# A change to a kernel

A Trainium2 kernel in raw Bass. Each change is traced through the code before it is run; then its result is given, and at the end why.

## The inputs

From the reference program:

~~~python
D_MODEL = 1024
BATCH = 1
SEQ = 512
DEPTH = 1
D_CONV = D_MODEL
CONV_WIDTH = 3
MLA_HEADS = 8
QK_NOPE = 128
QK_ROPE = 64
V_HEAD = 128
Q_LORA = 256
KV_LORA = 128
ROPE_THETA = 10000.0
Q_BLOCK = 128
MEM_LEN = 256
MEM_HEADS = 4
MEM_HEAD_DIM = D_MODEL // MEM_HEADS
N_EXPERTS = 16
EXPERT_FF = 1024
CAPACITY_FACTOR = 2
EPS = 1e-6
IN_COLS = 3 * D_CONV + Q_LORA + KV_LORA + QK_ROPE + 2 * D_MODEL
CHUNK = 64
N_META = 16
POOL_WIDTH = 512
POOL_GROUPS = 4
POOL_GROUP_DIM = POOL_WIDTH // POOL_GROUPS
POOL_WINDOWS = (2, 4, 8, 16)
GLA_HEADS = 4
GLA_DK = 64
GLA_DV = 128
GLA_KEY = GLA_HEADS * GLA_DK
GLA_VAL = GLA_HEADS * GLA_DV
GLA_GATE_RANK = 16
GLA_TAU = 16.0
D_FF = 4 * D_MODEL
IN_SIZES = (POOL_WIDTH, GLA_KEY, GLA_KEY, GLA_VAL, GLA_VAL, GLA_GATE_RANK, D_MODEL, D_MODEL)
N_IN = sum(IN_SIZES)
IN_SPLITS = [int(s) for s in np.cumsum(IN_SIZES)[:-1]]
_drawn_inputs = setup_inputs
def setup_inputs(seed=0):
    out = dict(first_inputs(seed))
    for name, value in second_inputs(seed + 1).items():
        if name != "x":
            out[name + "_2"] = value
    return out
def setup_inputs(seed=0):
    import zlib
    import numpy as np
    out = dict(_drawn_inputs(seed))
    spreads = {}
    factors = {'conv_b': 3.412,
     'q_norm_g': 8.0,
     'kv_norm_g': 8.0,
     'b_gate': 6.712,
     'norm_mem_g': 8.0,
     'norm_memkv_g': 8.0,
     'norm_moe_g': 3.392,
     'b_gate_2': 4.665,
     'gla_norm_2': 4.116}
    for name, (base, spread) in spreads.items():
        noise = np.random.default_rng([zlib.crc32(name.encode()), seed]).standard_normal(out[name].shape)
        drawn = base * np.exp(spread * noise) if base else spread * noise
        out[name] = __import__('jax').numpy.asarray(drawn.astype(out[name].dtype))
    for name, factor in factors.items():
        out[name] = (out[name] * factor).astype(out[name].dtype)
    return out
~~~

## The kernel

This version passes the check below. Parts that the changes do not touch are left out, as marked.

~~~python
from contextlib import ExitStack
import concourse.bass as bass
from concourse import mybir
import numpy as np
F32 = mybir.dt.float32
F32R = mybir.dt.float32r
I32 = mybir.dt.int32
ALU = mybir.AluOpType
ACT = mybir.ActivationFunctionType
AX_X = mybir.AxisListType.X
P = 128
D = 1024
KT = D // P
S = 512
TT = S // P
# ... lines 16 to 29 left out
META = 16
CHUNK = 64
LK = 64
TOK = META + S
LEVELS = 6
# ... lines 35 to 48 left out
STREAM = [("conv", 12), ("lat", 2), ("glog", 8), ("conv_out", 4), ("mla_out", 4), ("mix_out", 4),
          ("memkv", 8), ("memq", 4), ("mem_out", 4), ("zk", 1), ("zlr", 1),
          ("zq", 1), ("zv", 2), ("za", 2), ("zr", 2), ("zga", 4), ("pool_out", 2), ("zgb", 4),
          ("gla_out", 2), ("w_out", 4), ("ffn", 8 * NFF)]
U0 = {}
_at = 0
for _name, _n in STREAM:
    U0[_name] = _at
    _at += _n
EUNITS = 24
ESLOTS = 12
X_BASE = {"mem": 0, "moe": KT, "fin1": KT + KT * EPAIRS}
X_BASE["mix2"] = X_BASE["fin1"] + KT
X_BASE["ffn"] = X_BASE["mix2"] + KT
X_BASE["fin2"] = X_BASE["ffn"] + KT * NFF
NORMS = ["mix1", "mem", "moe", "fin1", "mix2", "ffn", "fin2"]
SPLIT_NORMS = ["mix1", "mem", "mix2", "ffn"]
HN_NORMS = ["mix1", "mem", "moe", "mix2", "ffn"]
# ... lines 67 to 74 stand in the diff
        self.sem, self.count, self.at, self.loop, self.off = sem, 0, {}, None, 0
        self.tile, self.banks = None, {}
    def mark(self, ins, label):
        ins.then_inc(self.sem, 1)
        self.banks[label] = self.tile
        if self.loop is None:
            self.count += 1
            self.at[label] = (self.count, None)
        else:
            self.off += 1
            self.at.setdefault(label, (self.off, self.loop))
# ... lines 86 to 95 left out
def build(nc, t, out, stop=None):
    with ExitStack() as ctx:
        base = 16512
        arena = ctx.enter_context(nc.sbuf_tensor("arena", [P, 53200], F32))
        def place(name, shape, dtype, offset):
            return nc.alloc_sbuf_tensor_at(name, shape, dtype, offset=offset)
# ... lines 102 to 112 left out
        ident = fixed("ident", [P, P])
# ... lines 114 to 116 left out
        sq_at = at[0]
        sq = fixed("sq", [P, 4, S])
        t_at = at[0]
        T = fixed("T", [P, 2, S])
# ... lines 121 to 131 left out
        de = fixed("de", [P, 2, 8])
        R = at[0]
        assert R + 108 * 1024 <= base + 53200 * 4, (R, base + 53200 * 4)
        K = 1024
# ... lines 136 to 187 left out
        YO = place("YO", [P, D], F32, sq_at)
        GA, GB = G1, G2
        PH_hi = place("PH_hi", [P, 4, S], F32R, R + 48 * K)
        PH_lo = place("PH_lo", [P, 4, S], F32R, R + 56 * K)
        b2 = [R + 64 * K]
        def second(name, shape, dtype=F32):
            h = place(name, shape, dtype, b2[0])
            b2[0] += int(np.prod(shape[1:])) * 4
            return h
        qt = T
        k2_at = b2[0]
        k2 = second("k2", [P, 2, TOK])
        B2 = second("B2", [P, 2, TOK])
        v2 = second("v2", [P, TT, 512])
        aa_at = b2[0]
        AA = second("AA", [P, 4, TOK])
        SR = second("SR", [P, 4, S])
        s2_at = b2[0]
        S2 = second("S2", [P, 2, 2 * TT, P])
        pmix = second("pmix", [P, 4, P])
        assert b2[0] <= R + 108 * K
        tmp2 = place("tmp2", [P, 2, TOK], F32, aa_at)
        FQ = place("FQ", [P, 2, S], F32, aa_at)
        FK = place("FK", [P, 2, S], F32, aa_at + 4 * K)
        QE = place("QE", [P, 2, S], F32, aa_at)
        KD = place("KD", [P, 2, TOK], F32, aa_at + 4 * K)
        ZB = place("ZB", [P, 2, TOK], F32, s2_at)
        reset = place("reset", [P, TOK], F32, s2_at + 4224)
        gate_up = place("gate_up", [META, 256], F32, s2_at + 4224 + 2112)
        win = place("win", [P, 2, TOK], F32, s2_at)
        lrt = place("lrt", [META, TOK], F32, std_at)
        meta_v = place("meta_v", [P, 4, META], F32, std_at + 2176)
        F = place("F", [P, 2, S], F32, sq_at)
        KDT = place("KDT", [P, TT, 256], F32, sq_at)
        lmask = place("lmask", [P, LEVELS + 1, P], F32, sq_at + 4 * K)
        KDM = place("KDM", [META, 256], F32, sq_at + 4 * K)
        VMT = place("VMT", [META, 512], F32, sq_at + 5 * K)
        ST = [place("ST0", [P, 8, P], F32, t_at), place("ST1", [P, 8, P], F32, std_at)]
        OG = place("OG", [P, 4, S], F32, R)
        OG_sq = place("OG_sq", [P, 4, S], F32, R + 8 * K)
        OG_std = place("OG_std", [P, 4, S], F32, R + 16 * K)
        OG_hi = place("OG_hi", [P, 4, S], F32R, k2_at)
        OG_lo = place("OG_lo", [P, 4, S], F32R, k2_at + 8 * K)
        FF_hi, FF_lo = (place("FF_hi", [P, KT, S], F32R, R + 32 * K),
                        place("FF_lo", [P, KT, S], F32R, R + 48 * K))
        assert k2_at + 16 * K <= aa_at
        bank = [ctx.enter_context(nc.psum_tensor(f"bank{i}", [P, S], F32)) for i in range(8)]
        def sem(name):
            return ctx.enter_context(nc.semaphore(name))
        consts_in = sem("consts_in")
        lmask_in = sem("lmask_in")
        x_in = [sem(f"x_in{i}") for i in range(4)]
        rope_in = sem("rope_in")
        ones_set = sem("ones_set")
        raw_in = [sem(f"raw_in{i}") for i in range(RAW)]
        kr_dup_in = sem("kr_dup_in")
        ew_in = [sem(f"ew_in{i}") for i in range(ESLOTS)]
        w_hi_ready = sem("w_hi_ready")
        w_lo_ready = sem("w_lo_ready")
# ... lines 247 to 324 left out
        b_ready = sem("b_ready")
# ... lines 326 to 332 left out
        qe_exp = sem("qe_exp")
        kd_sub = sem("kd_sub")
        kd_exp = sem("kd_exp")
        qe_ready = sem("qe_ready")
        kd_ready = sem("kd_ready")
        kdt_ready = sem("kdt_ready")
        st_ready = sem("st_ready")
        og_sq_ready = sem("og_sq_ready")
        og_std_ready = sem("og_std_ready")
        og_n_ready = sem("og_n_ready")
        og_hi_ready = sem("og_hi_ready")
# ... lines 344 to 358 left out
        marks = Marks(pe_done)
# ... lines 360 to 372 left out
        def _(pe):
            mark = marks.mark
            pending = [None] * NB
            n_tile = [0]
            def tile(free):
                b = n_tile[0] % NB
                n_tile[0] += 1
                if pending[b] is not None:
                    pe.wait_ge(*pending[b])
                pending[b] = free
                marks.tile = bank[b]
                return bank[b]
# ... lines 385 to 396 left out
            def dense_tiles(u, name, m0, n, rhs, free, kt=8, ready=None, u_label=None, count=2):
                w = unit(u, kt)
                for i in range(count):
                    o = tile(free(m0 + i))
                    for k in range(kt):
                        if ready is not None and i == 0 and m0 == 0:
                            pe.wait_ge(ready[0], ready[1] + k + 1)
                        ins = mm3(o[:, 0:n], [x[:, k, i * P:(i + 1) * P] for x in w],
                                  [x[:, k, 0:n] for x in rhs], k == 0, k == kt - 1)
                    mark(ins, (name, m0 + i))
                marks.at[("unit", u)] = marks.at[(name, m0 + count - 1)]
            def norm_sums(name):
# ... lines 409 to 412 left out
                pe.matmul(bank[4][:, :], ones[:, :], sq[:, 0, :], start=True, stop=False)
                pe.wait_ge(sq_ready, 8 * n + KT)
                mark(pe.matmul(bank[4][:, :], ones[:, :], sq[:, 1, :], start=False, stop=True), ("ss", n, KT - 1))
                marks.banks[("ss", n, KT - 1)] = bank[4]
            H = [H_hi, H_lo]
# ... lines 418 to 420 left out
            for k in range(KT):
                ins = pe.matmul(bank[5][:, 0:META], ones[:, :], meta_sq[:, k, :], start=(k == 0), stop=(k == KT - 1))
# ... lines 423 to 425 left out
            for i in range(4):
                u = U0["conv"] + 3 * i
                dense_tiles(u, "xc", 2 * i, S, H, lambda m: (xc_copied, m + 1), ready=ready0)
                dense_tiles(u + 1, "gc", 2 * i, S, H, lambda m: (conv_v_ready, m + 1))
                dense_tiles(u + 2, "gb", 2 * i, S, H, lambda m: (conv_c_ready, m + 1))
# ... lines 431 to 551 left out
            for h in range(MHEADS):
                if h + 1 < MHEADS:
                    mem_scores(h + 1)
                for j in range(2):
                    o = tile((mpt_1 if j else mpt_0, h + 1))
                    for i in range(TT):
                        pe.wait_ge(mp_ready, 4 * h + i + 1)
                        ins = pe.transpose(o[:, i * P:(i + 1) * P], mp[:, h % 2, i, j * P:(j + 1) * P], ident[:, :])
# ... lines 560 to 568 left out
            for i in range(4):
                dense_tiles(U0["mem_out"] + i, "mem_out", 2 * i, S, H, lambda m: (x_ready, 8 + m + 1),
# ... lines 571 to 574 left out
            for tt in range(TT):
                for k in range(KT):
                    if tt == 0:
                        pe.wait_ge(hn_ready, 16 + k + 1)
                    ins = pe.matmul(o[:, tt * EXPERTS:(tt + 1) * EXPERTS], HF[:, k, tt * P:(tt + 1) * P],
                                    w_router[:, k, :], start=(k == 0), stop=(k == KT - 1))
            mark(ins, "logits")
            for tt in range(TT):
                for dh in range(2):
                    o = tile((tk_ready, 2 * tt + dh + 1))
                    for i in range(4):
                        ins = pe.transpose(o[:, i * P:(i + 1) * P], HF[:, 4 * dh + i, tt * P:(tt + 1) * P], ident[:, :])
                    mark(ins, ("tk", tt, dh))
            pe.wait_ge(aff_ready, 1)
            o = tile((pos_t_ready, 1))
            for tt in range(TT):
                ins = pe.transpose(o[0:EXPERTS, tt * P:(tt + 1) * P], aff[:, tt, :], ident[:, :])
# ... lines 592 to 594 left out
            for tt in range(TT):
                ins = pe.transpose(o[:, tt * EXPERTS:(tt + 1) * EXPERTS], aff_t[:, tt * P:(tt + 1) * P],
                                   ident[0:EXPERTS, 0:EXPERTS])
            mark(ins, "pos")
            def gather(j):
                pe.wait_ge(oh_ready, j + 1)
                for g in range(2):
                    o = tile((xg_ready, 2 * j + (g + 1)))
                    for i in range(4):
                        c = slice((4 * g + i) * P, (4 * g + i + 1) * P)
                        for tt in range(TT):
                            ins = pe.matmul(o[:, i * P:(i + 1) * P], TK[:, tt, c], OH[:, tt, :],
                                            start=(tt == 0), stop=(tt == TT - 1))
# ... lines 608 to 610 left out
            for g in range(2):
                marks.at[("xg_first", g)] = marks.at.pop(("xg", g))
                marks.banks[("xg_first", g)] = marks.banks.pop(("xg", g))
            flush()
            def experts(it, last):
                o = tile((ot_ready, it + 1))
                pe.wait_ge(oh_ready, it + 1)
                for tt in range(TT):
                    ins = pe.transpose(o[:, tt * P:(tt + 1) * P], OH[:, tt, :], ident[:, :])
                mark(ins, "ot")
                o = tile((gs_ready, 2 * it + 2))
                for tt in range(TT):
                    ins = pe.matmul(o[:, 0:2], OH[:, tt, :], aff[:, tt, bass.ds(2 * it, 2)],
                                    start=(tt == 0), stop=(tt == TT - 1))
# ... lines 625 to 640 left out
                def at_turn(fh):
                    pe.wait_ge(a_ready, 2 * it + (fh + 1))
                    o = tile((at_ready, 2 * it + (fh + 1)))
                    for i in range(4):
                        ins = pe.transpose(o[:, i * P:(i + 1) * P], A[:, fh, i * P:(i + 1) * P], ident[:, :])
# ... lines 646 to 664 left out
            marks.start()
            with pe.Fori(0, EPAIRS - 1) as it:
                experts(it, False)
            marks.restart()
            experts(EPAIRS - 1, True)
            marks.end(EPAIRS)
# ... lines 671 to 673 left out
            def meta_tile(u, name, free, count=2):
# ... lines 675 to 681 left out
                marks.at[("unit", u)] = marks.at[name]
            def zfree(name):
                return lambda m: (z_copied, Z[f"{name}{m}"])
            dense_tiles(U0["zk"], "zk", 0, S, H, zfree("k"), ready=(h_lo_ready, 16))
            pe.wait_ge(meta_lo_ready, 1)
            meta_tile(U0["zk"], "km", "km")
            dense_tiles(U0["zlr"], "zlr", 0, S, H, lambda m: (z_copied, Z["lr"]), count=1)
            meta_tile(U0["zlr"], "lrm", "lrm", 1)
            dense_tiles(U0["zq"], "zq", 0, S, H, zfree("q"))
            pe.wait_ge(z_copied, Z["lrm"])
            pe.wait_ge(b2_in, 16 * N_B2)
            for i in range(2):
                o = tile((zb_ready, i + 1))
                mark(pe.matmul(o[:, :], gate_up[:, i * P:(i + 1) * P], lrt[:, META:TOK], start=True, stop=True), ("z", i))
# ... lines 696 to 700 left out
            for c in range(2):
                u = U0["zv"] + c
                w = unit(u)
                for j in range(2):
                    o = tile((z_copied, Z[f"v{2 * c + j}"]))
                    for i in range(2):
                        tt = 2 * j + i
                        for k in range(KT):
                            ins = mm3(o[:, i * UC:(i + 1) * UC], [x[:, k, tt * P:(tt + 1) * P] for x in H],
# ... lines 710 to 712 left out
            for c in range(2):
                dense_tiles(U0["za"] + c, "za", 2 * c, S, H, zfree("a"))
                meta_tile(U0["za"] + c, ("am", c), f"am{c}")
            for c in range(2):
                dense_tiles(U0["zr"] + c, "zr", 2 * c, S, H, zfree("r"))
            for g in range(4):
                pe.wait_ge(pool_ready, g + 1)
                o = tile((ph_lo_ready, g + 1))
                mark(pe.matmul(o[:, :], pmix[:, g, :], AA[:, g, META:TOK], start=True, stop=True), ("pmix", g))
            def level(l):
                if l < LEVELS:
                    pe.wait_ge(f_ready, l + 1)
                a, b, o0 = (FK, FQ, 0) if l < LEVELS else (k2, qt, META)
                for j in range(4):
                    if l:
                        pe.wait_ge(s_ready, 4 * (l - 1) + j + 1)
                    o = marks.tile = bank[4 + j]
                    r = slice((j % 2) * LK, (j % 2 + 1) * LK)
                    for i in range(4):
                        cp, hp = 2 * (j // 2) + i // 2, i % 2
                        ins = pe.matmul(o[:, i * P:(i + 1) * P], a[r, hp, o0 + cp * P:o0 + (cp + 1) * P],
                                        b[r, hp, cp * P:(cp + 1) * P], start=True, stop=True)
                    mark(ins, ("lev", l, j))
            for i in range(4):
                dense_tiles(U0["zga"] + i, "zga", 2 * i, S, H, zfree("ga"))
                level(i)
            for i in range(2):
# ... lines 740 to 767 stand in the diff
                r = slice(0, META) if c < 0 else slice((c % 2) * CHUNK, (c % 2 + 1) * CHUNK)
                for hp in range(2):
                    kk = KDM[r, hp * P:(hp + 1) * P] if c < 0 else KDT[r, c // 2, hp * P:(hp + 1) * P]
                    vv = VMT[r, hp * 256:(hp + 1) * 256] if c < 0 else v2[r, c // 2, hp * 256:(hp + 1) * 256]
                    ins = pe.matmul(o[:, hp * 256:(hp + 1) * 256], kk, vv, start=True, stop=True)
# ... lines 773 to 793 stand in the diff
            for i in range(4):
                dense_tiles(U0["w_out"] + i, "w_out", 2 * i, S, H,
                            lambda m: (x_ready, X_BASE["ffn"] + m + 1), ready=(y2_lo_ready, 0))
            norm_sums("ffn")
            flush()
            def hidden(it):
                u0 = U0["ffn"]
                FF = [FF_hi, FF_lo]
                for i in range(8):
                    pe.wait_ge(w_lo_ready, 8 * it + (u0 + i + 1))
                    w = [dense(w_slot(u0 + i, h)) for h in (True, False)]
                    for j in range(2):
# ... lines 806 to 808 left out
                        for k in range(KT):
# ... lines 810 to 813 left out
                            ins = mm3(o[:, :], [x[:, k, j * P:(j + 1) * P] for x in w],
                                      [x[:, k, :] for x in (H if i < 4 else FF)], k == 0, k == KT - 1)
                        mark(ins, ("ff", i, j))
                flush()
            marks.start()
            with pe.Fori(0, NFF - 1) as it:
                hidden(it)
            marks.restart()
            hidden(NFF - 1)
            marks.end(NFF)
            norm_sums("fin2")
        def done(eng, label, it=0):
            eng.wait_ge(pe_done, marks.value(label, it))
            return marks.banks.get(label)
        @block.scalar
        def _(act):
            def split_hi(u):
# ... lines 831 to 835 left out
                act.activation(w_slot(u, True), raw[:, u % RAW, :], ACT.Copy).then_inc(w_hi_ready, 1)
# ... lines 837 to 846 left out
            def root(name):
                done(act, ("ss", NORMS.index(name), KT - 1))
                act.activation(std[:, :], bank[4][:, :], ACT.Sqrt, bias=eps, scale=1.0 / D).then_inc(std_ready, 1)
            def his(name, ms=range(KT)):
                n = HN_NORMS.index(name)
                for m in ms:
                    act.wait_ge(hn_ready, 8 * n + m + 1)
                    act.activation(H_hi[:, m, :], T[:, m % 2, :], ACT.Copy).then_inc(h_hi_ready, 1)
# ... lines 855 to 859 left out
            act.activation(meta_sq[:, 0, :], bank[5][:, 0:META], ACT.Sqrt, bias=eps, scale=1.0 / D)\
# ... lines 861 to 865 left out
            act.activation(meta_hi[:, :, :], meta[:, :, :], ACT.Copy).then_inc(meta_hi_ready, 1)
            for i in range(4):
                u = U0["conv"] + 3 * i
                for m in (2 * i, 2 * i + 1):
# ... lines 870 to 872 left out
                    act.activation(V[:, m % 2, 1:S + 1], o[:, :], ACT.Copy).then_inc(xc_copied, 1)
                split_hi(u + 2)
                split_hi(u + 3)
                for m in (2 * i, 2 * i + 1):
                    act.wait_ge(conv_c_ready, m + 1)
                    act.activation(C_hi[:, m, :], T[:, m % 2, :], ACT.Copy).then_inc(c_hi_ready, 1)
                split_hi(u + 4)
            for m, dst in enumerate([cqn[:, 0, :], cqn[:, 1, :], ckvn[:, :], kr[:, :]]):
# ... lines 881 to 883 left out
                act.activation(dst, o[:, :], ACT.Copy).then_inc(lat_copied, 1)
# ... lines 885 to 889 left out
            for i in range(8):
# ... lines 891 to 897 left out
                if i == 0:
                    done(act, "ss_q")
                    act.activation(std[:, :], bank[4][:, :], ACT.Sqrt, bias=eps, scale=1.0 / (2 * P))\
                       .then_inc(lat_std_ready, 1)
                    done(act, "ss_kv")
                    act.activation(sq[:, 3, :], bank[5][:, :], ACT.Sqrt, bias=eps, scale=1.0 / P)\
# ... lines 904 to 906 left out
            def heads(it):
                def copy(label, dst, s):
                    o = done(act, label, it)
                    src = o if label != "qrope" else bank[5]
                    act.activation(dst, src[:, :], ACT.Copy).then_inc(s, 1)
                def exps(h):
                    for i in range(TT):
                        s = 4 * h + i
                        act.wait_ge(nb_ready, 8 * it + (s + 1))
                        o = marks.banks[("sc", h, i)]
                        act.activation(pr[:, i, :], o[:, :], ACT.Exp, bias=nb[:, s:s + 1], scale=QKH ** -0.5,
# ... lines 918 to 937 left out
            for i in range(4):
                for m in (2 * i, 2 * i + 1):
                    act.wait_ge(m_ready, m + 1)
                    act.activation(H_hi[:, m, :], G1[:, m, :], ACT.Copy).then_inc(m_hi_ready, 1)
                split_hi(U0["mla_out"] + i + 2)
                if i == 1:
                    done(act, "mem_ss")
                    act.activation(std[:, 0:MEM], bank[5][:, 0:MEM], ACT.Sqrt, bias=eps, scale=1.0 / D)\
                       .then_inc(mem_std_ready, 1)
            for i in range(4):
                for k in (2 * i, 2 * i + 1):
                    act.wait_ge(mem_n_ready, k + 1)
                    act.activation(MM_hi[:, k, :], memx[:, k, :], ACT.Copy).then_inc(mem_hi_ready, 1)
                split_hi(U0["mix_out"] + i + 2)
            squares("mem")
            for i in range(8):
                for j in range(2):
# ... lines 955 to 960 left out
                    act.activation(dst, o[:, 0:UC], ACT.Copy).then_inc(mkv_ready, 1)
# ... lines 962 to 967 left out
            for i in range(4):
                for m in (2 * i, 2 * i + 1):
                    o = done(act, ("mq", m))
                    act.activation(mq[:, m, :], o[:, :], ACT.Copy).then_inc(mq_ready, 1)
                split_hi(U0["memq"] + i + 2)
            def mem_exps(h):
                for i in range(TT):
# ... lines 975 to 978 left out
                    o = marks.banks[("msc", h, i // 2)]
                    act.activation(mp[:, h % 2, i, :], o[:, (i % 2) * MEM:(i % 2 + 1) * MEM], ACT.Exp,
# ... lines 981 to 983 left out
            for h in range(MHEADS):
# ... lines 985 to 987 left out
                act.activation(mpt[:, 0, :], o[:, :], ACT.Copy).then_inc(mpt_0, 1)
                for i in range(2):
                    o = done(act, ("mpv", h, i))
                    act.activation(H_hi[:, 2 * h + i, :], o[:, :], ACT.Copy).then_inc(mo_hi_ready, 1)
# ... lines 992 to 996 left out
            act.activation(aff[:, :, :], aff[:, :, :], ACT.Exp).then_inc(logit_exp, 1)
            for tt in range(TT):
                for dh in range(2):
                    o = done(act, ("tk", tt, dh))
                    act.activation(TK[:, tt, dh * S:(dh + 1) * S], o[:, :], ACT.Copy).then_inc(tk_ready, 1)
            def four_tiles(dst, o, g, s):
                act.activation(dst[:, 4 * g:4 * g + 4, :], o[:, :].rearrange("p (a b) -> p a b", a=4),
                               ACT.Copy).then_inc(s, 1)
            for g in range(2):
                four_tiles(XG, done(act, ("xg_first", g)), g, xg_ready)
            def experts(it, last):
# ... lines 1008 to 1015 left out
                for dh in range(2):
                    o = done(act, ("mu", 19 + 4 * dh), it)
                    act.activation(YO[:, dh * S:(dh + 1) * S], o[:, :], ACT.Copy, scale=gs[:, 0:1]).then_inc(yo_ready, 1)
# ... lines 1019 to 1032 left out
            def z_copy(label, name, dst, cols=None, rows=P, func=ACT.Copy, view=None, **kw):
# ... lines 1034 to 1038 left out
            for m in range(2):
                z_copy(("zk", m), f"k{m}", k2[:, m, META:TOK])
            z_copy("km", "km", k2[:, :, 0:META], cols=2 * META, view=2)
            split_hi(U0["zk"] + 2)
            z_copy(("zlr", 0), "lr", lrt[:, META:TOK], rows=META)
# ... lines 1044 to 1046 left out
            for m in range(2):
                z_copy(("zq", m), f"q{m}", qt[:, m, :], scale=LK ** -0.5)
            split_hi(U0["zq"] + 2)
            for c in range(2):
                for j in range(2):
                    z_copy(("zv", 2 * c + j), f"v{2 * c + j}", v2[:, 2 * j:2 * j + 2, c * UC:(c + 1) * UC], view=2)
                z_copy(("vm", c), f"vm{c}", meta_v[:, 2 * c:2 * c + 2, :], cols=2 * META, view=2)
                split_hi(U0["zv"] + c + 2)
                if c == 0:
                    act.wait_ge(abs_ready, 1)
                    act.activation(tmp2[:, :, :], tmp2[:, :, :], ACT.Exp, scale=-1.0).then_inc(act_step, 1)
                    act.wait_ge(act_step, 1)
                    act.activation(tmp2[:, :, :], tmp2[:, :, :], ACT.Ln, bias=one).then_inc(ln_ready, 1)
            act.wait_ge(b_ready, 2)
            for c in range(2):
                for m in (2 * c, 2 * c + 1):
                    z_copy(("za", m), f"a{m}", AA[:, m, META:TOK])
# ... lines 1064 to 1069 left out
            for g in range(4):
                o = done(act, ("pmix", g))
                act.activation(PH_hi[:, g, :], o[:, :], ACT.Copy, scale=vec("pool_scale_2", g)).then_inc(ph_hi_ready, 1)
            def decay(l):
                act.wait_ge(f_abs, l + 1)
                act.activation(F[:, :, :], F[:, :, :], ACT.Exp, scale=-1.0).then_inc(f_exp, 1)
            for i in range(4):
                decay(i)
                for m in (2 * i, 2 * i + 1):
                    z_copy(("zga", m), f"ga{m}", GA[:, m, :], func=ACT.Sigmoid)
                split_hi(U0["zga"] + i + 2)
            for i in range(2):
# ... lines 1082 to 1098 stand in the diff
                act.activation(OG_sq[:, h, :], OG[:, h, :], ACT.Square).then_inc(og_sq_ready, 1)
            for h in range(4):
# ... lines 1101 to 1109 stand in the diff
                    act.activation(H_hi[:, m, :], GA[:, m, :], ACT.Copy).then_inc(y2_hi_ready, 1)
                split_hi(U0["gla_out"] + i + 2)
            for i in range(4):
                split_hi(U0["w_out"] + i + 2)
                if i:
                    squares("ffn", (2 * i - 2, 2 * i - 1))
            squares("ffn", (6, 7))
            root("ffn")
            his("ffn")
            def hidden(it, last):
                u0 = U0["ffn"]
                for i in range(8):
                    if i < 4:
# ... lines 1123 to 1127 left out
                        for m in (2 * i, 2 * i + 1):
                            act.wait_ge(ff_ready, 8 * it + (m + 1))
                            act.activation(FF_hi[:, m, :], T[:, m % 2, :], ACT.Copy).then_inc(ff_hi_ready, 1)
                    if not (last and i + 2 >= 8):
# ... lines 1132 to 1134 left out
                        act.activation(w_slot(u, True), raw[:, u % RAW, :], ACT.Copy).then_inc(w_hi_ready, 1)
# ... lines 1136 to 1141 left out
        def _(dve):
# ... lines 1143 to 1147 left out
            def rest(dst, src, hi_part):
                return dve.tensor_tensor(out=dst, in0=src, in1=hi_part.bitcast(F32), op=ALU.subtract)
            def split_lo(u):
                dve.wait_ge(w_hi_ready, u + 1)
                rest(w_slot(u, False), raw[:, u % RAW, :], w_slot(u, True)).then_inc(w_lo_ready, 1)
# ... lines 1153 to 1186 left out
            link(dve.tensor_tensor(out=meta[:, :, :], in0=meta[:, :, :],
                                   in1=vecs[:, g0:g0 + KT].unsqueeze(2).broadcast_to([P, KT, META]), op=ALU.mult))
            dve.tensor_tensor(out=meta[:, :, :], in0=meta[:, :, :],
                              in1=meta_sq[:, 0, :].unsqueeze(1).broadcast_to([P, KT, META]), op=ALU.mult)\
               .then_inc(meta_n_ready, 1)
            norm_start("mix1")
            split_lo(0)
            split_lo(1)
# ... lines 1195 to 1198 left out
            for i in range(4):
                u = U0["conv"] + 3 * i
                split_lo(u + 2)
# ... lines 1202 to 1215 left out
                split_lo(u + 3)
                for m in (2 * i, 2 * i + 1):
                    o = done(dve, ("gb", m))
# ... lines 1219 to 1225 left out
                split_lo(u + 4)
            split_lo(U0["lat"] + 2)
            split_lo(U0["lat"] + 3)
            split_lo(U0["glog"] + 2)
# ... lines 1230 to 1241 left out
            dve.tensor_tensor(out=T[:, 0, :], in0=bank[6][:, :], in1=sin_t[:, :], op=ALU.mult)
            link(dve.tensor_tensor(out=T[:, 1, :], in0=kr[:, :], in1=cos_t[:, :], op=ALU.mult))
            dve.tensor_tensor(out=kr[:, :], in0=T[:, 0, :], in1=T[:, 1, :], op=ALU.add).then_inc(lat_ready, 1)
            for i in range(1, 8):
                split_lo(U0["glog"] + i + 2)
            for i in range(4):
# ... lines 1248 to 1251 left out
                split_lo(U0["conv_out"] + i + 2)
            def heads(it):
# ... lines 1254 to 1275 left out
                def values(h):
# ... lines 1277 to 1280 left out
                    o = marks.banks[("pv", h)]
# ... lines 1282 to 1284 left out
                dve.tensor_tensor(out=T[:, 0, :], in0=bank[6][:, :], in1=sin_t[:, :], op=ALU.mult)\
# ... lines 1286 to 1328 left out
            for i in range(4):
                split_lo(U0["memq"] + i + 2)
# ... lines 1331 to 1344 left out
            for h in range(MHEADS):
# ... lines 1346 to 1349 left out
                for i in range(2):
                    dve.wait_ge(mo_hi_ready, 2 * h + i + 1)
                    o = marks.banks[("mpv", h, i)]
                    rest(H_lo[:, 2 * h + i, :], o[:, :], H_hi[:, 2 * h + i, :]).then_inc(mo_lo_ready, 1)
            for i in range(4):
# ... lines 1355 to 1359 left out
                if i < 2:
                    split_lo(U0["mem_out"] + i + 2)
# ... lines 1362 to 1368 left out
            dve.tensor_tensor(out=aff[:, :, :], in0=lg, in1=mx[:, 0:TT].unsqueeze(2).broadcast_to([P, TT, EXPERTS]),
                              op=ALU.subtract).then_inc(logit_ready, 1)
# ... lines 1371 to 1373 left out
            dve.tensor_tensor(out=aff[:, :, :], in0=aff[:, :, :],
                              in1=ri[:, 0:TT].unsqueeze(2).broadcast_to([P, TT, EXPERTS]), op=ALU.mult)\
# ... lines 1376 to 1391 left out
            def one_hot(j):
                dve.tensor_tensor(out=OH[:, :, :].rearrange("p t (e s) -> p t e s", e=2),
                                  in0=slot_ids[:, :].unsqueeze(1).unsqueeze(1).broadcast_to([P, TT, 2, CAP]),
                                  in1=pos[:, :, bass.ds(2 * j, 2)].unsqueeze(3).broadcast_to([P, TT, 2, CAP]),
# ... lines 1396 to 1425 left out
            split_lo(U0["zk"])
            split_lo(U0["zk"] + 1)
# ... lines 1428 to 1431 left out
            split_lo(U0["zk"] + 2)
            split_lo(U0["zlr"] + 2)
            dve.wait_ge(b2_in, 16 * N_B2)
            for i in range(2):
                o = done(dve, ("z", i))
                dve.tensor_scalar(ZB[:, i, META:TOK], o[:, :], vec("b_gate_2", i), None, ALU.add).then_inc(zb_ready, 1)
            o = done(dve, "zm")
            g0 = VEC["b_gate_2"]
            dve.tensor_tensor(out=ZB[:, :, 0:META], in0=o[:, 0:2 * META].rearrange("p (a b) -> p a b", a=2),
                              in1=vecs[:, g0:g0 + 2].unsqueeze(2).broadcast_to([P, 2, META]), op=ALU.add)\
# ... lines 1442 to 1445 left out
            split_lo(U0["zq"] + 2)
            dve.wait_ge(ln_ready, 1)
            link(dve.scalar_tensor_tensor(out=ZB[:, :, :], in0=ZB[:, :, :], scalar=0.0, in1=tmp2[:, :, :],
                                          op0=ALU.min, op1=ALU.subtract))
            link(dve.tensor_scalar(ZB[:, :, :], ZB[:, :, :], 1.0 / 16.0, None, ALU.mult))
            for i in range(2):
                dve.tensor_tensor_scan(B2[:, i, :], reset[:, :], ZB[:, i, :], 0.0, ALU.mult, ALU.add)\
                   .then_inc(b_ready, 1)
            split_lo(U0["zv"] + 2)
            split_lo(U0["zv"] + 3)
            dve.wait_ge(b_ready, 2)
            for c in range(2):
                dve.wait_ge(z_copied, Z[f"am{c}"])
                for g in (2 * c, 2 * c + 1):
# ... lines 1460 to 1462 left out
                    for j in range(g + 1):
                        dst = win[:, j % 2, :]
                        link(dve.tensor_tensor(out=dst[:, 2 * n - 1:TOK], in0=src[:, 2 * n - 1:TOK],
                                               in1=src[:, n - 1:TOK - n], op=ALU.add))
                        src, n = dst, 2 * n
                    dve.scalar_tensor_tensor(out=AA[:, g, META:TOK], in0=src[:, META:TOK], scalar=1.0 / n,
                                             in1=AA[:, g, META:TOK], op0=ALU.mult, op1=ALU.subtract)\
                       .then_inc(pool_ready, 1)
                split_lo(U0["za"] + c + 2)
            dve.wait_ge(pool_ready, 4)
            link(dve.memset(S2[:, :, :, :], 0.0))
            for c in range(2):
                split_lo(U0["zr"] + c + 2)
            for g in range(4):
                dve.wait_ge(ph_hi_ready, g + 1)
                o = marks.banks[("pmix", g)]
                dve.scalar_tensor_tensor(out=PH_lo[:, g, :], in0=o[:, :], scalar=vec("pool_scale_2", g),
                                         in1=PH_hi[:, g, :].bitcast(F32), op0=ALU.mult, op1=ALU.subtract)\
                   .then_inc(ph_lo_ready, 1)
            def factors(l):
                w = CHUNK >> l
                if l:
                    done(dve, ("lev", l - 1, 3))
                    dve.wait_ge(f_ready, l)
                b = B2[:, :, META:TOK].rearrange("p a (n c) -> p a n c", c=w)
                link(dve.tensor_tensor(out=F[:, :, :].rearrange("p a (n c) -> p a n c", c=w), in0=b,
                                       in1=b[:, :, :, w // 2:w // 2 + 1].broadcast_to([P, 2, S // w, w]),
                                       op=ALU.subtract))
# ... lines 1491 to 1493 left out
                link(dve.tensor_tensor(out=FQ[:, :, :], in0=qt[:, :, :], in1=F[:, :, :], op=ALU.mult))
                dve.tensor_tensor(out=FK[:, :, :], in0=k2[:, :, META:TOK], in1=F[:, :, :], op=ALU.mult)\
                   .then_inc(f_ready, 1)
            dve.wait_ge(lmask_in, 16)
            def choose(l):
                for j in range(4):
                    if l or j:
                        dve.wait_ge(s_ready, 4 * l + j)
                    o = done(dve, ("lev", l, j))
                    dve.copy_predicated(S2[:, j % 2, 4 * (j // 2):4 * (j // 2) + 4, :],
                                        lmask[:, l, :].bitcast(I32).unsqueeze(1).broadcast_to([P, 4, P]),
                                        o[:, :].rearrange("p (a b) -> p a b", a=4)).then_inc(s_ready, 1)
            factors(0)
            for i in range(4):
                split_lo(U0["zga"] + i + 2)
                choose(i)
                factors(i + 1)
            for i in range(2):
                for m in range(4 * i, 4 * i + 4):
                    o = done(dve, ("pool_out", m))
                    dve.wait_ge(z_copied, Z[f"ga{m}"])
                    dve.tensor_tensor(out=GA[:, m, :], in0=o[:, :], in1=GA[:, m, :], op=ALU.mult).then_inc(ya_ready, 1)
                split_lo(U0["pool_out"] + i + 2)
# ... lines 1517 to 1548 stand in the diff
                if c >= 0:
                    dve.wait_ge(st_ready, 4 * (c + 1))
                for hp in range(2):
                    for e in range(2):
                        r = slice(e * LK, (e + 1) * LK)
                        u = o[r, hp * 256 + e * P:hp * 256 + (e + 1) * P]
                        if c < 0:
                            dve.tensor_copy(ST[hp][r, 0, :], u).then_inc(st_ready, 1)
                        else:
                            dve.scalar_tensor_tensor(out=ST[hp][r, c + 1, :], in0=ST[hp][r, c, :],
                                                     scalar=de[r, hp, c:c + 1], in1=u,
                                                     op0=ALU.mult, op1=ALU.add).then_inc(st_ready, 1)
            for h in range(4):
                dve.wait_ge(og_std_ready, h + 1)
                link(dve.reciprocal(OG_std[:, h, :], OG_std[:, h, :]))
                link(dve.scalar_tensor_tensor(out=OG[:, h, :], in0=OG[:, h, :], scalar=vec("gla_norm_2", h),
                                              in1=OG_std[:, h, :], op0=ALU.mult, op1=ALU.mult))
                dve.tensor_tensor(out=OG[:, h, :], in0=OG[:, h, :], in1=SR[:, h, :], op=ALU.mult)\
                   .then_inc(og_n_ready, 1)
# ... lines 1568 to 1575 stand in the diff
                    dve.wait_ge(z_copied, Z[f"gb{m}"])
                    link(dve.tensor_tensor(out=GB[:, m, :], in0=o[:, :], in1=GB[:, m, :], op=ALU.mult))
                    dve.tensor_tensor(out=GA[:, m, :], in0=GA[:, m, :], in1=GB[:, m, :], op=ALU.add)\
                       .then_inc(y2_ready, 1)
                    dve.wait_ge(y2_hi_ready, m + 1)
                    rest(H_lo[:, m, :], GA[:, m, :], H_hi[:, m, :]).then_inc(y2_lo_ready, 1)
                split_lo(U0["gla_out"] + i + 2)
            for i in range(4):
                for m in (2 * i, 2 * i + 1):
                    o = done(dve, ("w_out", m))
                    dve.tensor_tensor(out=X[:, m, :], in0=o[:, :], in1=X[:, m, :], op=ALU.add).then_inc(x_ready, 1)
                split_lo(U0["w_out"] + i + 2)
# ... lines 1588 to 1624 left out
        def _(sp):
# ... lines 1626 to 1642 left out
            for i in range(4):
# ... lines 1644 to 1646 left out
                if i == 0:
                    for dst, src in ((ident, t["ident"]), (rot_c, t["rot"]), (cos_t, t["cos"]), (sin_t, t["sin"])):
# ... lines 1649 to 1728 left out
            matrix("zgb", z, 4, 2064 + D)
            half_k("gla_out", t["w_gla_out_2"])
# ... lines 1731 to 1747 left out
def constants():
    c = {"ident": np.eye(P, dtype=np.float32)}
# ... lines 1750 to 1760 left out
    reset = np.ones(TOK, np.float32)
    reset[0] = 0.0
    reset[META::CHUNK] = 0.0
    c["reset"] = np.tile(reset, (P, 1))
    i = np.arange(P)
    m = np.zeros((P, LEVELS + 1, P), np.float32)
# ... lines 1767 to 1800 left out
~~~

## The check

Each version is built for the chip and then run in the instruction-level simulator with its race detector on. The run must end, and the outputs must be finite and agree with the reference within bounds. A version can fail by a data race, a semaphore race, a deadlock, NaN or inf, wrong values, a read of memory that it has not written, or a refusal by the build. The simulator fills memory that was never written with NaN and refuses most reads of bytes that still belong to an earlier tile.

## Change 1, to the kernel above

~~~diff
--- before.py
+++ after.py
@@ -67,8 +67,8 @@
 Z = {}
 for _name in (["k0", "k1", "km", "lr", "lrm", "q0", "q1", "v0", "v1", "vm0", "v2", "v3", "vm1",
                "a0", "a1", "am0", "a2", "a3", "am1"] + [f"r{i}" for i in range(4)]
-              + [f"ga{i}" for i in range(8)] + [f"gb{i}" for i in range(8)]
-              + [f"o{i}" for i in range(4)]):
+              + [f"ga{i}" for i in range(8)] + [f"gb{i}" for i in range(4)]
+              + [f"o{i}" for i in range(4)] + [f"gb{i}" for i in range(4, 8)]):
     Z[_name] = len(Z) + 1
 class Marks:
     def __init__(self, sem):
@@ -740,28 +740,26 @@
                 dense_tiles(U0["pool_out"] + i, "pool_out", 4 * i, S, [PH_hi, PH_lo],
                             lambda m: (ya_ready, m + 1), kt=4, ready=(ph_lo_ready, 0), count=4)
                 level(4 + i)
-            for i in range(4):
-                dense_tiles(U0["zgb"] + i, "zgb", 2 * i, S, H, zfree("gb"))
-                if i == 0:
-                    level(LEVELS)
-                if i == 2:
-                    pe.wait_ge(kd_ready, 2)
-                    for j in range(2):
-                        o = tile((kdt_ready, j + 1))
-                        for a in range(2):
-                            tt = 2 * j + a
-                            for hp in range(2):
-                                ins = pe.transpose(o[:, (2 * a + hp) * P:(2 * a + hp + 1) * P],
-                                                   KD[:, hp, META + tt * P:META + (tt + 1) * P], ident[:, :])
-                        mark(ins, ("kdt", j))
-                    o = tile((kdt_ready, 3))
+            dense_tiles(U0["zgb"], "zgb", 0, S, H, zfree("gb"))
+            level(LEVELS)
+            dense_tiles(U0["zgb"] + 1, "zgb", 2, S, H, zfree("gb"))
+            pe.wait_ge(kd_ready, 2)
+            for j in range(2):
+                o = tile((kdt_ready, j + 1))
+                for a in range(2):
+                    tt = 2 * j + a
                     for hp in range(2):
-                        ins = pe.transpose(o[0:META, hp * P:(hp + 1) * P], KD[:, hp, 0:META], ident[:, :])
-                    mark(ins, "kdm")
-                    o = tile((kdt_ready, 4))
-                    for h in range(4):
-                        ins = pe.transpose(o[0:META, h * P:(h + 1) * P], meta_v[:, h, :], ident[:, :])
-                    mark(ins, "vmt")
+                        ins = pe.transpose(o[:, (2 * a + hp) * P:(2 * a + hp + 1) * P],
+                                           KD[:, hp, META + tt * P:META + (tt + 1) * P], ident[:, :])
+                mark(ins, ("kdt", j))
+            o = tile((kdt_ready, 3))
+            for hp in range(2):
+                ins = pe.transpose(o[0:META, hp * P:(hp + 1) * P], KD[:, hp, 0:META], ident[:, :])
+            mark(ins, "kdm")
+            o = tile((kdt_ready, 4))
+            for h in range(4):
+                ins = pe.transpose(o[0:META, h * P:(h + 1) * P], meta_v[:, h, :], ident[:, :])
+            mark(ins, "vmt")
             pe.wait_ge(kdt_ready, 4)
             for c in range(-1, 7):
                 o = tile((st_ready, 4 * (c + 1) + 4))
@@ -773,21 +771,23 @@
                 mark(ins, ("u", c))
             pe.wait_ge(s_ready, 4 * (LEVELS + 1))
             pe.wait_ge(qe_ready, 1)
-            pe.wait_ge(st_ready, 32)
             for h in range(4):
                 r = slice((h % 2) * LK, (h % 2 + 1) * LK)
                 o = tile((z_copied, Z[f"o{h}"]))
                 for cp in range(TT):
-                    pe.matmul(o[:, cp * P:(cp + 1) * P], v2[:, cp, h * P:(h + 1) * P], S2[:, h % 2, 2 * cp + h // 2, :],
-                              start=True, stop=False)
-                    for par in range(2):
-                        c = 2 * cp + par
-                        ins = pe.matmul(o[:, c * CHUNK:(c + 1) * CHUNK], ST[h // 2][r, c, :],
-                                        QE[r, h // 2, c * CHUNK:(c + 1) * CHUNK], start=False, stop=(par == 1))
+                    pe.matmul(o[:, cp * P:(cp + 1) * P], v2[:, cp, h * P:(h + 1) * P],
+                              S2[:, h % 2, 2 * cp + h // 2, :], start=(cp == 0), stop=False)
+                pe.wait_ge(st_ready, 32)
+                for c in range(8):
+                    ins = pe.matmul(o[:, c * CHUNK:(c + 1) * CHUNK], ST[h // 2][r, c, :],
+                                    QE[r, h // 2, c * CHUNK:(c + 1) * CHUNK], start=False, stop=(c == 7))
                 mark(ins, ("o", h))
             for h in range(4):
                 pe.wait_ge(og_sq_ready, h + 1)
+                marks.tile = bank[4 + h]
                 mark(pe.matmul(bank[4 + h][:, :], ones[:, :], OG_sq[:, h, :], start=True, stop=True), ("og_ss", h))
+            for i in range(2, 4):
+                dense_tiles(U0["zgb"] + i, "zgb", 2 * i, S, H, zfree("gb"))
             for i in range(2):
                 dense_tiles(U0["gla_out"] + i, "gla_out", 4 * i, S, [OG_hi, OG_lo],
                             lambda m: (y2_ready, m + 1), kt=4, ready=(og_lo_ready, 0), count=4)
@@ -1082,17 +1082,22 @@
                 decay(4 + i)
                 done(act, ("unit", U0["pool_out"] + i))
                 split_hi(U0["pool_out"] + i + 2)
-            for i in range(4):
-                if i == 1:
-                    done(act, ("lev", LEVELS - 1, 3))
-                    act.wait_ge(b_ready, 2)
-                    act.activation(QE[:, :, :], B2[:, :, META:TOK], ACT.Exp).then_inc(qe_exp, 1)
-                    act.activation(de[:, :, :], B2[:, :, META + CHUNK - 1:TOK:CHUNK], ACT.Exp).then_inc(qe_exp, 1)
-                    act.wait_ge(kd_sub, 2)
-                    act.activation(KD[:, :, :], KD[:, :, :], ACT.Exp).then_inc(kd_exp, 1)
+            def gates_b(i):
                 for m in (2 * i, 2 * i + 1):
                     z_copy(("zgb", m), f"gb{m}", GB[:, m, :], func=ACT.Sigmoid)
+                    if i >= 2:
+                        h = m - 4
+                        act.wait_ge(og_n_ready, h + 1)
+                        act.activation(OG_hi[:, h, :], OG[:, h, :], ACT.Copy).then_inc(og_hi_ready, 1)
                 split_hi(U0["zgb"] + i + 2)
+            gates_b(0)
+            done(act, ("lev", LEVELS - 1, 3))
+            act.wait_ge(b_ready, 2)
+            act.activation(QE[:, :, :], B2[:, :, META:TOK], ACT.Exp).then_inc(qe_exp, 1)
+            act.activation(de[:, :, :], B2[:, :, META + CHUNK - 1:TOK:CHUNK], ACT.Exp).then_inc(qe_exp, 1)
+            act.wait_ge(kd_sub, 2)
+            act.activation(KD[:, :, :], KD[:, :, :], ACT.Exp).then_inc(kd_exp, 1)
+            gates_b(1)
             for h in range(4):
                 z_copy(("o", h), f"o{h}", OG[:, h, :])
                 act.wait_ge(z_copied, Z[f"o{h}"])
@@ -1101,9 +1106,8 @@
                 done(act, ("og_ss", h))
                 act.activation(OG_std[:, h, :], bank[4 + h][:, :], ACT.Sqrt, bias=eps, scale=1.0 / P)\
                    .then_inc(og_std_ready, 1)
-            for h in range(4):
-                act.wait_ge(og_n_ready, h + 1)
-                act.activation(OG_hi[:, h, :], OG[:, h, :], ACT.Copy).then_inc(og_hi_ready, 1)
+            gates_b(2)
+            gates_b(3)
             for i in range(2):
                 for m in range(4 * i, 4 * i + 4):
                     act.wait_ge(y2_ready, m + 1)
@@ -1517,32 +1521,29 @@
                 choose(4 + i)
                 if i == 0:
                     factors(5)
-            for i in range(4):
-                if i == 1:
-                    choose(LEVELS)
-                    b = B2[:, :, META:TOK].rearrange("p a (n c) -> p a n c", c=CHUNK)
-                    dve.tensor_tensor(out=KD[:, :, META:TOK].rearrange("p a (n c) -> p a n c", c=CHUNK),
-                                      in0=b[:, :, :, CHUNK - 1:CHUNK].broadcast_to([P, 2, S // CHUNK, CHUNK]), in1=b,
-                                      op=ALU.subtract).then_inc(kd_sub, 1)
-                    dve.tensor_tensor(out=KD[:, :, 0:META],
-                                      in0=B2[:, :, META - 1:META].broadcast_to([P, 2, META]), in1=B2[:, :, 0:META],
-                                      op=ALU.subtract).then_inc(kd_sub, 1)
-                    dve.wait_ge(qe_exp, 2)
-                    dve.tensor_tensor(out=QE[:, :, :], in0=QE[:, :, :], in1=qt[:, :, :], op=ALU.mult)\
-                       .then_inc(qe_ready, 1)
-                    dve.wait_ge(kd_exp, 1)
-                    dve.tensor_tensor(out=KD[:, :, :], in0=KD[:, :, :], in1=k2[:, :, :], op=ALU.mult)\
-                       .then_inc(kd_ready, 2)
-                split_lo(U0["zgb"] + i + 2)
-                if i == 2:
-                    for j in range(2):
-                        o = done(dve, ("kdt", j))
-                        dve.tensor_copy(KDT[:, 2 * j:2 * j + 2, :], o[:, :].rearrange("p (a b) -> p a b", a=2))\
-                           .then_inc(kdt_ready, 1)
-                    o = done(dve, "kdm")
-                    dve.tensor_copy(KDM[:, :], o[0:META, 0:256]).then_inc(kdt_ready, 1)
-                    o = done(dve, "vmt")
-                    dve.tensor_copy(VMT[:, :], o[0:META, :]).then_inc(kdt_ready, 1)
+            split_lo(U0["zgb"] + 2)
+            b = B2[:, :, META:TOK].rearrange("p a (n c) -> p a n c", c=CHUNK)
+            done(dve, ("lev", LEVELS - 1, 3))
+            dve.tensor_tensor(out=KD[:, :, META:TOK].rearrange("p a (n c) -> p a n c", c=CHUNK),
+                              in0=b[:, :, :, CHUNK - 1:CHUNK].broadcast_to([P, 2, S // CHUNK, CHUNK]), in1=b,
+                              op=ALU.subtract).then_inc(kd_sub, 1)
+            dve.tensor_tensor(out=KD[:, :, 0:META],
+                              in0=B2[:, :, META - 1:META].broadcast_to([P, 2, META]), in1=B2[:, :, 0:META],
+                              op=ALU.subtract).then_inc(kd_sub, 1)
+            choose(LEVELS)
+            dve.wait_ge(qe_exp, 2)
+            dve.tensor_tensor(out=QE[:, :, :], in0=QE[:, :, :], in1=qt[:, :, :], op=ALU.mult).then_inc(qe_ready, 1)
+            dve.wait_ge(kd_exp, 1)
+            dve.tensor_tensor(out=KD[:, :, :], in0=KD[:, :, :], in1=k2[:, :, :], op=ALU.mult).then_inc(kd_ready, 2)
+            split_lo(U0["zgb"] + 3)
+            for j in range(2):
+                o = done(dve, ("kdt", j))
+                dve.tensor_copy(KDT[:, 2 * j:2 * j + 2, :], o[:, :].rearrange("p (a b) -> p a b", a=2))\
+                   .then_inc(kdt_ready, 1)
+            o = done(dve, "kdm")
+            dve.tensor_copy(KDM[:, :], o[0:META, 0:256]).then_inc(kdt_ready, 1)
+            o = done(dve, "vmt")
+            dve.tensor_copy(VMT[:, :], o[0:META, :]).then_inc(kdt_ready, 1)
             dve.wait_ge(qe_ready, 1)
             for c in range(-1, 7):
                 o = done(dve, ("u", c))
@@ -1568,8 +1569,11 @@
                 if h:
                     dve.wait_ge(og_hi_ready, h)
                     rest(OG_lo[:, h - 1, :], OG[:, h - 1, :], OG_hi[:, h - 1, :]).then_inc(og_lo_ready, 1)
+                if h == 2:
+                    split_lo(U0["gla_out"])
             dve.wait_ge(og_hi_ready, 4)
             rest(OG_lo[:, 3, :], OG[:, 3, :], OG_hi[:, 3, :]).then_inc(og_lo_ready, 1)
+            split_lo(U0["gla_out"] + 1)
             for i in range(2):
                 for m in range(4 * i, 4 * i + 4):
                     o = done(dve, ("gla_out", m))
~~~

### Trace

1. Hunks in diff order.
   - `Z`: `gb4..gb7` are numbered after `o0..o3`.
   - PE: `zgb` units 0 and 1, `level(LEVELS)` and the kdt/kdm/vmt transposes are unrolled. Units 2 and 3 move behind the `("og_ss", h)` matmuls.
   - PE `o` tiles: one `start` per bank, four v2/S2 products, then `st_ready` 32, then eight ST/QE products.
   - PE `og_ss`: sets `marks.tile`.
   - ACT: `gates_b(i)`; for i of 2 and 3 it runs after the `OG_std` roots and also makes `OG_hi`.
   - DVE: the `KD` subtractions move ahead of `choose(LEVELS)`.
   - DVE: `split_lo` of `gla_out` units 0 and 1 moves into and after the OG loop.

2. Does the numbering in `Z` match the ACT order? `gates_b(0)` and `gates_b(1)` copy gb0 to gb3, the h loop copies o0 to o3, and `gates_b(2)` and `gates_b(3)` copy gb4 to gb7. The new list says the same, so each `zfree` wait and each DVE wait on `Z[f"gb{m}"]` names the right copy.

3. Does the single `start` per bank give the right sum? At cp=0, `start=(cp == 0)` clears the written bits of the whole 2 KiB bank over all quadrants and writes columns 0..127. At cp=1, 2, 3 the bits of the columns are clear, so the product overwrites. Then c=0..7 adds onto 64 columns each, where the bits are set. The Trainium skill's PSUM page gives exactly this rule, and all outputs cover 128 partitions. The sum is right.

4. Can a state be read early? The u loop runs c=-1..6, four increments each, hence 32. `pe.wait_ge(st_ready, 32)` stands before the first ST read of each h. S2 is guarded by `s_ready` 28 and QE by `qe_ready` 1. These reads are ordered.

5. KD moved forward: `KD` shares bytes with `FK` (`aa_at + 4 * K`). The last FK reader is level 5, and `done(dve, ("lev", LEVELS - 1, 3))` precedes the write. Level 6 reads k2 and qt. ACT has the same done before writing QE over FQ. KD's exp waits for `kd_sub` 2, and both subtractions now come earlier. Nothing is lost.

6. Is there a wait cycle? DVE at h=1 waits `og_hi_ready` 1. ACT gives it in `gates_b(2)`, m=4, after `("zgb", 4)` and `og_n_ready` 1. PE reaches zgb 4 after four `og_sq_ready` increments and needs w_lo of unit zgb+2, which DVE made earlier. At h=2 DVE waits `og_hi_ready` 2 (m=5), then splits `gla_out`, whose hi part ACT makes at the end of `gates_b(2)`. At h=3 it waits `og_hi_ready` 3 (m=6), needing zgb+3, already split. The final wait, for 4, needs m=7 and `og_n_ready` 4. There is no cycle in the printed lines.

7. `OG_hi` and `OG_lo` lie at `k2_at`, over k2, B2 and v2. The last v2 read is in the o tiles, which precede every `og_n_ready`. Safe. Banks 4..7 for `og_ss` come after `s_ready` 28, so the level tiles are drained.

8. The moved reads of units 2 and 3: `dense_tiles(U0["zgb"] + i, ..., S, H, ...)` reads all of H_hi and H_lo for tiles 4..7, now after OG, OG_sq and OG_std begin to be written. Formerly all H reads of this phase preceded the o tiles. Does anything written there share bytes with H? H's placement is in lines left out, so it is bounded by a sum.

9. Live bytes when OG is written, at per-partition sizes:
   - X, [P, 8, S], 16K.
   - GA 16K and GB 16K, both live to the gla_out stage (GB's first half already holds gates).
   - Weight units are 8 x 256 x 4 = 8K. Hi and lo for two units take 32K, since unit u+2 is prepared while u+1 is still to be used. Raw takes 8K per slot, two slots likely (RAW is not printed).
   - OG, OG_sq, OG_std: R..R+24K.
   - sq 8K and T 4K.
   - second-phase area: 4224+4224+8192+8448+8192+8192+2048 = 43520 bytes, 42.5K.
   - ident and ones 1K, std at least 2K.

   Without H this is 16+32+32+16+24+12+42.5+3 = 177.5K. H_hi and H_lo add 32K, giving 209.5K. The arena is 53200 x 4 = 212800 bytes, 207.8K, before vecs, rot and meta are counted. So a disjoint H does not fit, if raw has two slots.

10. Which buffer shares? X, GA, GB and the weights must survive OG, but H could be given up in the earlier order. The layout agrees: b2 starts at R+64K, PH takes R+48K to 64K, and FF_hi and FF_lo take R+32K to 64K while H is also live in `hidden`. That leaves R..R+32K for H_hi and H_lo, the place of OG, OG_sq (H_hi) and OG_std (first half of H_lo). This is an inference, but the byte sum is hard to satisfy otherwise.

11. What happens under that overlap? ACT writes OG and OG_sq before `og_sq_ready` 4, so zgb 4 on PE comes after them in order and reads their bytes instead of H. The order does not hold for later writers. ACT writes `OG_std[:, h, :]` after `("og_ss", h)`, and DVE then writes the reciprocal there and `OG[:, h, :]` again. PE issues zgb 4..7 right after `og_ss` 3 with waits only on `z_copied` and w_lo. No wait of PE orders its H reads behind `og_std_ready` or `og_n_ready`. PE's reads and the writes of `OG_std` by ACT and of `OG` by DVE for h = 0 and 1 are unordered on every schedule, and the engines run independently.

12. Remaining places: `OG_hi` reads OG after `og_n_ready`, and `rest` follows `og_hi_ready`. H_hi is rewritten for y2 only after `y2_ready`, behind gla_out, hence behind zgb 7 on PE. Those are ordered.

13. Weighing: numbering, accumulation, states and waits hold. The riskiest new access is the late H read by `zgb` units 2 and 3 against the OG buffers at R. By the byte sum it most likely overlaps, and the writes of `OG_std` by ACT and of `OG` by DVE for h = 0 and 1 beside it have no ordering wait. The race should be reported before the wrong sums are compared. If H had its own place, the version would pass.

Verdict before the run: it fails with a data race (chance of passing: 17 in 100).

### Result

The version read memory that it had not written, or went out of bounds.

~~~text
RuntimeError: Attempt to read data for sbuf tensor H_hi_70 (id: 28) accessed memory that's potentially conflicting with
  - OG_145 (line 101, 
~~~

## Trying a fix

Steps 8 to 11 found it: the message, cut after `line 101`, names `H_hi_70`, read under `OG_145`. A repair must move `OG`, and likely `OG_sq` and `OG_std` too, to dead bytes; `OG` takes those of `OG_hi`, which moves too. The late `zgb` units stay.

~~~diff
--- before.py
+++ after.py
@@ -224,8 +224,8 @@
         VMT = place("VMT", [META, 512], F32, sq_at + 5 * K)
         ST = [place("ST0", [P, 8, P], F32, t_at), place("ST1", [P, 8, P], F32, std_at)]
-        OG = place("OG", [P, 4, S], F32, R)
-        OG_sq = place("OG_sq", [P, 4, S], F32, R + 8 * K)
-        OG_std = place("OG_std", [P, 4, S], F32, R + 16 * K)
-        OG_hi = place("OG_hi", [P, 4, S], F32R, k2_at)
+        OG = place("OG", [P, 4, S], F32, k2_at)
+        OG_sq = place("OG_sq", [P, 4, S], F32, sq_at)
+        OG_std = place("OG_std", [P, 4, S], F32, s2_at)
+        OG_hi = place("OG_hi", [P, 4, S], F32R, aa_at)
         OG_lo = place("OG_lo", [P, 4, S], F32R, k2_at + 8 * K)
         FF_hi, FF_lo = (place("FF_hi", [P, KT, S], F32R, R + 32 * K),
~~~

Each buffer needs 8192 bytes. `OG` fits in k2 and B2 (8448), `OG_sq` in sq, whose KDT, KDM and VMT end with the u matmuls. `OG_std` takes S2 and `OG_hi` takes AA, both dead after the o tiles, which precede every `og_ss`. `OG_lo` stays clear of `OG`. The remaining risks are a left-out user of these bytes and a second fault, such as a wait cycle or the bank's accumulation; both look smaller than the cured overlap. Chance of passing: 80 in 100.

The patched version passed the check.

The pass confirms that, in the simulator, the new places of `OG`, `OG_sq`, `OG_std` and `OG_hi` end the refused read and bring no new fault; the patched version was not run on a chip. The patch cures the fault and gives up no part of the change, since the late `zgb` units stay. That `OG_sq` and `OG_std` also met H was a guess at left-out lines, and no run moved them alone. `OG` need not be the one to move: a place of its own for H, if the left-out layout has room, would end the overlap as well.

## Why change 1 failed

The rule is the check's own: most reads of bytes that still belong to an earlier tile are refused, even when waits order the overwrite before the read. Before the change, all four `zgb` units stood ahead of the `o` tiles in PE's order. ACT's first write to `OG` waits for an `o` tile, so H had been read for the last time in this phase by then.

H's place is not printed, but by the overlap that the message names and the printed waits a chip would be harmed too (not run): the matmuls would take OG values as activations.

The trace in hindsight. The trace found the defect but ranked its symptoms wrongly. Step 11 says that ACT writes OG and OG_sq before `og_sq_ready` 4, so that zgb 4 "reads their bytes instead of H". Given the overlap, that overwritten read happens on every schedule. Step 13 nevertheless forecast that "The race should be reported before the wrong sums are compared", setting the race only against wrong values. It left out the check's refusal of such reads.

The wait `pe.wait_ge(og_sq_ready, h + 1)` would have shown it: the first bad read meets a finished overwrite on every schedule, whether or not it also races with a later write.

Step 9 lists the whole second-phase area under "Live bytes when OG is written", but in the printed lines k2 and B2 have had their last reads by then, and the patch puts `OG` there. Its sum counts places held at some time in this phase, not live bytes.

Step 11's race between late H reads and DVE's second write of `OG` needs only the overlap that the message names. The race with the `OG_std` writes rests on step 10's inferred place of `H_lo`, since the printed part of the message names only `H_hi` and `OG`. The patched version removes the first with `OG` at `k2_at` and, if that place is right, the second with `OG_std` at `s2_at`.

To carry over. When a change moves a reader of a long-lived buffer behind writes to buffers placed at fixed offsets, check whether they share bytes. If a wait puts the overwrite before the read, expect that the read may be refused, even where a race with a later write stands beside it.
